# A change to a kernel

A Trainium2 kernel in raw Bass. Each change is traced through the code before it is run; then its result is given, and at the end why.

## The inputs

From the reference program:

~~~python
D_MODEL = 1024
BATCH = 1
SEQ = 256
DEPTH = 1
DEC_BATCH = 8
DEC_SEQ = 8
PAST_LEN = 2048
PAGE_SIZE = 128
HEAD_DIM = 64
N_Q_HEADS = 8
N_KV_HEADS = 2
GROUP = N_Q_HEADS // N_KV_HEADS
ATTN_WIDTH = N_Q_HEADS * HEAD_DIM
KV_WIDTH = N_KV_HEADS * HEAD_DIM
WINDOW = 128
ROPE_THETA = 500000.0
ROPE_DIM = HEAD_DIM // 4
CONV_WIDTH = D_MODEL - ATTN_WIDTH
CONV_K = 31
MIX_WIDTH = ATTN_WIDTH + CONV_WIDTH
IN_WIDTH = ATTN_WIDTH + 2 * KV_WIDTH + 2 * CONV_WIDTH
N_EXPERTS = 32
TOP_K = 4
D_FF = D_MODEL
SWIGLU_LIMIT = 7.0
SWIGLU_ALPHA = 1.702
MOE_BLOCK = 256
RMS_EPS = 1e-5
LN_EPS = 1e-5
kernel_name = "hymba_swa_sink_conformer_conv_moe_step"
_drawn_inputs = setup_inputs
def setup_inputs(seed: int = 0) -> dict:
    key = jax.random.key(seed)
    ks = jax.random.split(key, 24)
    f32 = jnp.float32
    nrm = lambda k, shape, s: jax.random.normal(k, shape, f32) * s
    return {
        "x_prompt": nrm(ks[0], (BATCH, SEQ, D_MODEL), 1.0),
        "x_sample": nrm(ks[1], (DEC_BATCH, DEC_SEQ, D_MODEL), 1.0),
        "cache_k": nrm(ks[2], (DEPTH, DEC_BATCH, WINDOW, N_KV_HEADS, HEAD_DIM), 1.0),
        "cache_v": nrm(ks[3], (DEPTH, DEC_BATCH, WINDOW, N_KV_HEADS, HEAD_DIM), 1.0),
        "state_conv": nrm(ks[4], (DEPTH, DEC_BATCH, CONV_K - 1, CONV_WIDTH), 0.5),
        "attn_norm_g": 1.0 + nrm(ks[5], (DEPTH, D_MODEL), 0.01),
        "w_in": nrm(ks[6], (DEPTH, D_MODEL, IN_WIDTH), D_MODEL ** -0.5),
        "attn_sinks": nrm(ks[7], (DEPTH, N_Q_HEADS), 0.5),
        "conv_w": nrm(ks[8], (DEPTH, CONV_K, CONV_WIDTH), CONV_K ** -0.5),
        "conv_b": nrm(ks[9], (DEPTH, CONV_WIDTH), 0.01),
        "conv_ln_g": 1.0 + nrm(ks[10], (DEPTH, CONV_WIDTH), 0.01),
        "conv_ln_b": nrm(ks[11], (DEPTH, CONV_WIDTH), 0.01),
        "w_out": nrm(ks[12], (DEPTH, MIX_WIDTH, D_MODEL), MIX_WIDTH ** -0.5),
        "ffn_norm_g": 1.0 + nrm(ks[13], (DEPTH, D_MODEL), 0.01),
        "router_w": nrm(ks[14], (DEPTH, D_MODEL, N_EXPERTS), D_MODEL ** -0.5),
        "router_b": nrm(ks[15], (DEPTH, N_EXPERTS), 0.01),
        "w1": nrm(ks[16], (DEPTH, N_EXPERTS, D_MODEL, 2 * D_FF), D_MODEL ** -0.5),
        "b1": nrm(ks[17], (DEPTH, N_EXPERTS, 2 * D_FF), 0.01),
        "w2": nrm(ks[18], (DEPTH, N_EXPERTS, D_FF, D_MODEL), D_FF ** -0.5),
        "b2": nrm(ks[19], (DEPTH, N_EXPERTS, D_MODEL), 0.01),
        "final_norm_g": 1.0 + nrm(ks[20], (D_MODEL,), 0.01),
    }
def setup_inputs(seed=0):
    import zlib
    import numpy as np
    out = dict(_drawn_inputs(seed))
    spreads = {}
    factors = {'attn_sinks': 8.0, 'b1': 8.0, 'b2': 8.0, 'final_norm_g': 5.882}
    for name, (base, spread) in spreads.items():
        noise = np.random.default_rng([zlib.crc32(name.encode()), seed]).standard_normal(out[name].shape)
        drawn = base * np.exp(spread * noise) if base else spread * noise
        out[name] = __import__('jax').numpy.asarray(drawn.astype(out[name].dtype))
    for name, factor in factors.items():
        out[name] = (out[name] * factor).astype(out[name].dtype)
    return out
~~~

## The kernel

This version passes the check below. Parts that the changes do not touch are left out, as marked.

~~~python
from contextlib import ExitStack
import concourse.bass as bass
from concourse import mybir
F32 = mybir.dt.float32
U32 = mybir.dt.uint32
I32 = mybir.dt.int32
ALU = mybir.AluOpType
ACT = mybir.ActivationFunctionType
AX = mybir.AxisListType
P = 128
D = 1024
KD = D // P
NT = 3
TOK = 320
TPAD = NT * P
PROMPT = 256
NB = 8
NS = 8
W = 128
HD = 64
G = 4
# ... lines 22 to 25 left out
E = 32
F = 1024
FT = F // P
SLOTS = 64
TOPK = 4
XB = 4
MAXB = 54
MAGIC = 1.5 * 2.0 ** 23
HALF = 0.5 - 1.0 / 128
ORDER = (2, 0, 1)
# ... lines 36 to 38 left out
C_ID, C_UP, C_ONE, C_ROT, C_IS = 0, 128, 256, 384, 512
C_IM = 640
C_IE = C_IM + MAXB
C_TK = C_IE + E
C_PAD = C_TK + NT
C_S1 = C_PAD + NT + 1
C_SG = C_S1 + 1
C_E32 = C_SG + G
C_N = C_E32 + E + 1
# ... lines 48 to 59 left out
GATE, LIN, MIX = 0, 1, 2
SWITCH = 24
def tables():
# ... lines 63 to 88 left out
    pos = np.concatenate([np.arange(PROMPT), np.tile(2048 + np.arange(NS), NB)]).astype(np.float32)
# ... lines 90 to 92 left out
    scale = HD ** -0.5
# ... lines 94 to 112 left out
def hybrid_step(nc, x_prompt, x_sample, cache_k, cache_v, state_conv, attn_norm_g, w_in, attn_sinks,
# ... lines 114 to 116 left out
    with ExitStack() as ctx:
# ... lines 118 to 121 left out
        def bc(ap, n):
            return ap.unsqueeze(len(ap.shape)).to_broadcast([*ap.shape, n])
# ... lines 124 to 152 left out
        C = sb("C", [P, C_N])
        ident = C[:, C_ID:C_ID + P]
        ones = C[:, C_ONE:C_ONE + P]
        X = sb("X", [P, NT, D])
        XT = sb("XT", [P, KD, TPAD])
        mixT = XT
        M1 = sb("M1", [P, 2752])
        A = M1[:, 0:A_N]
        kv = M1[:, 1344:2112].rearrange("p (i n) -> p i n", i=NT)
        sg = M1[:, 2112:2752].rearrange("p (j t) -> p j t", j=2)
        H = [M1[:, 0:1024], M1[:, 1024:2048]]
        hTr = sb("hTr", [P, KD, P])
        ct_out = hTr[:, :, :].rearrange("p k t -> p (k t)")
        junk2 = M1[:, 2112:2752].bitcast(mybir.dt.bfloat16)[:, 0:D]
        par = sb("par", [P, 28])
        cwT = sb("cwT", [P, CJ, TAPS])
        b1q = sb("b1q", [P, 512])
        rw = sb("rw", [P, KD, E])
# ... lines 171 to 173 left out
        ssq, var, std, rstd = (small[:, 3 * n:3 * n + 3] for n in range(4))
# ... lines 175 to 178 left out
        cnt_i = sb("cnt_i", [1, 2 * E + 1], I32)
        stab = sb("stab", [P, MAXB], U32)
        ttab = sb("ttab", [P, MAXB + 2])
        wtab = sb("wtab", [P, MAXB + 2])
        gcol = sb("gcol", [P, 1], U32)
        XTf = XT[:, :, :].rearrange("p k t -> p (k t)")
        Xf = X[:, :, :].rearrange("p i n -> p (i n)")
        lg = M1[:, 2624:2720].rearrange("p (i e) -> p i e", i=NT)
        v8 = M1[:, 2720:2744].rearrange("p (i k) -> p i k", i=NT)
        i8 = sb("i8", [P, NT, 8], U32)
        idf = XTf[:, 120:132].rearrange("p (i k) -> p i k", i=NT)
        ge = XTf[:, 132:144].rearrange("p (i k) -> p i k", i=NT)
        gs = XTf[:, 144:147]
        mk = XTf[:, 148:160].rearrange("p (k i) -> p k i", k=TOPK)
        sk = XTf[:, 160:172].rearrange("p (k i) -> p k i", k=TOPK)
        oh = XTf[:, 192:576].rearrange("p (k i e) -> p k i e", k=TOPK, i=NT)
# ... lines 195 to 205 stand in the diff
        gate, lin = Xf[:, 1536:2048], Xf[:, 2048:2560]
        sig = Xf[:, 2560:3072]
        ysb = XTf[:, 0:512]
        swi = XTf[:, 512:1024]
        act_h = XTf[:, 1024:1536]
        hT = XTf[:, 1536:2048].rearrange("p (s h t) -> p s h t", s=4, h=2)
        sel = XTf[:, 2048:2112]
        back = XTf[:, 2688:3072]
        fin = WA[:, 0:3072].rearrange("p (i n) -> p i n", i=NT)
        junk = WA[:, 6144:9216].rearrange("p (i n) -> p i n", i=NT)
        gfin = M1[:, 0:1024]
        gfin2 = M1[:, 1024:1536]
        sel_ids = M1[:, 1536:1920]
        pair = M1[:, 1920:2048]
        b2q = hTr[:, 0:4, :].rearrange("p k t -> p (k t)")
        GT = M1[:, 2112:2112 + TPAD]
        PS = ctx.enter_context(nc.psum_tensor("PS", [P, 8, 512], F32))
# ... lines 223 to 228 left out
        w1_in = [[sem(f"w1_in{u}{c}") for c in range(4)] for u in range(2)]
        w2_in = [sem("w2_in0"), sem("w2_in1")]
        tail_in = sem("tail_in")
        out_done, new_out, y_out = sem("out_done"), sem("new_out"), sem("y_out")
        h_out = [sem(f"h_out{i}") for i in range(NT)]
        names = ("pads rstd_ok xna_ok early_tp st_tp par_ok st_ok pad_ok ssq_ok ssqv_ok var_ok std_ok xn_ok xt_tp xt_v xt_a ug_done sg_ok a_ok "
# ... lines 235 to 241 stand in the diff
        w1_used = [sem(f"w1_used{c}") for c in range(4)]
        g_ready, sig_ready = sem("g_ready"), sem("sig_ready")
        w2_used = [sem(f"w2_used{c}") for c in range(2)]
        h_ready, htp_ready, hT_ready = sem("h_ready"), sem("htp_ready"), sem("hT_ready")
        sel_ready, y_ready, back_ready, combined = sem("sel_ready"), sem("y_ready"), sem("back_ready"), sem("combined")
        b1_in, vstep, turn, b2_in = (sem(n) for n in ("b1_in", "vstep", "turn", "b2_in"))
# ... lines 248 to 271 left out
        def rows_of(k):
            o = 256 * chunk_of(k) + k // 4
            return slice(o, o + 255, 2)
# ... lines 275 to 290 left out
        OB = [(3, 4), (5, 6)]
        LATE = 7
# ... lines 293 to 295 left out
        def _(sp):
            for i in range(2):
                sp.dma_start(X[:, i, :], x_prompt[0, P * i:P * i + P, :]).then_inc(x_in[i], 16)
            sp.dma_start(X[0:64, 2, :], x_sample.rearrange("b t n -> (b t) n")).then_inc(x_in[2], 16)
            sp.dma_start(C[:, :], consts[:, 0:C_N]).then_inc(consts_in, 16)
# ... lines 301 to 316 left out
            for h in range(2):
                sp.dma_start(wout[64 * h:64 * h + 64, G:KD, :],
# ... lines 319 to 321 left out
            for n, (dst_p, dst_s) in enumerate(((nk_p, nk_sv), (nv_p, nv_sv))):
# ... lines 323 to 332 left out
            sp.wait_ge(S["conv_ok"], CJ)
            sp.dma_start(wout[:, 0:G, :], w_out[0, 512:1024, :].rearrange("(j p) n -> p j n", p=P)).then_inc(wout2_in, 16)
            sp.wait_ge(S["o_done"], 6)
            load_w1(sp, 0, 0, range(3, 4))
            load_w1(sp, 1, 1, range(3, 4))
            sp.wait_ge(S["mixc_ok"], CJ)
# ... lines 339 to 357 stand in the diff
                    for c in range(4):
                        sp.wait_ge(w1_used[c], end)
                        load_w1(sp, u, 2 * i + u + 2, [c])
                    for c in range(2):
                        sp.wait_ge(w2_used[c], end)
                        load_w2(sp, 2 * i + u + 1, [c])
            for e in range(SWITCH, E - 1):
                end = sp.value_load(cnt_i[0:1, E + e + 1:E + e + 2], min_val=1, max_val=MAXB - 2)
# ... lines 366 to 383 left out
        def _(act):
            step = [0]
            def own(ins):
                step[0] += 1
                ins.then_inc(S["act"], 1)
                act.wait_ge(S["act"], step[0])
# ... lines 390 to 393 left out
            for n, i in enumerate((0, 2)):
                act.wait_ge(x_in[i], 16)
                act.activation(XTf[:, 0:1024], X[:, i, :], ACT.Square, accum_out=ssq[:, i:i + 1]).then_inc(S["ssq_ok"], 1)
# ... lines 397 to 400 left out
            act.activation(xn[:, 2, :], X[:, 2, :], ACT.Copy, scale=rstd[:, 2:3]).then_inc(S["xna_ok"], 1)
            act.wait_ge(S["early_tp"], 1)
            act.copy(par[:, :], PS[:, 7, 0:28]).then_inc(S["par_ok"], 1)
            act.wait_ge(S["par_ok"], 1)
            for k in range(1, KD, 2):
                act.wait_ge(S["xt_tp"], k + 1)
                act.activation(XT[:, k, :], PS[:, k, 0:TPAD], ACT.Copy, scale=par[:, k:k + 1]).then_inc(S["xt_a"], 1)
            act.wait_ge(S["st_tp"], 1)
            act.copy(cwT[:, :, :], PS[:, 4, 0:CJ * TAPS].rearrange("p (j t) -> p j t", j=CJ)).then_inc(S["par_ok"], 1)
# ... lines 410 to 413 left out
            for j in range(CJ - 1):
# ... lines 415 to 417 left out
                act.activation(sg[:, j % 2, :], PS[:, UG[j][1], 0:TOK], ACT.Sigmoid).then_inc(S["sg_ok"], 1)
            act.wait_ge(S["kv_done"], 1)
            act.copy(kv[:, :, :], KVP).then_inc(S["kv_ok"], 1)
# ... lines 421 to 425 left out
            act.copy(kT, PS[:, 0, 0:TPAD]).then_inc(S["kT_ok"], 1)
            for g in range(G):
                act.wait_ge(S["rot_done"], g + 1)
                act.copy(qT[:, g, :], PS[:, 3 + g, 0:PROMPT])
                act.copy(qS[:, :, g, :], PS[:, 3 + g, PROMPT:TOK].rearrange("p (b t) -> p b t", b=NB)).then_inc(S["qT_ok"], 1)
# ... lines 431 to 445 left out
            def turned(n0, n1):
                for n in range(n0, n1):
                    turned_p(act, act.copy, n).then_inc(S["pt_ok"], 1)
# ... lines 449 to 458 left out
            act.activation(sg[:, 1, :], PS[:, UG[3][1], 0:TOK], ACT.Sigmoid).then_inc(S["sg_ok"], 1)
# ... lines 460 to 464 left out
            act.copy(mixT[:, 0:G, 0:W], PS[:, LATE, :].rearrange("p (g t) -> p g t", g=G)).then_inc(S["o_ok"], 1)
            turned(4, 8)
            act.wait_ge(S["ct_tp"], 1)
            act.copy(ct_out[0:CTX, 0:512], PS[0:CTX, 5, :]).then_inc(S["ct_ok"], 1)
            act.wait_ge(S["ct_tp"], 2)
            act.copy(ct_out[0:64, 512:1024], PS[0:64, 6, :]).then_inc(S["ct_ok"], 1)
            act.wait_ge(S["o_done"], 4)
            act.copy(mixT[:, 0:G, W:2 * W], PS[:, 1, :].rearrange("p (g t) -> p g t", g=G)).then_inc(S["o_ok"], 1)
            act.wait_ge(S["o_done"], 6)
            for q in range(2):
                t0 = PROMPT + 32 * q
                act.copy(mixT[:, 0:G, t0:t0 + 32].rearrange("p g (b t) -> p b g t", b=4),
                         PS[:, LATE, P * q:P * q + P].rearrange("p (b g t) -> p b g t", b=4, g=G)).then_inc(S["o_ok"], 1)
# ... lines 478 to 484 left out
            for j in range(CJ):
                act.wait_ge(S["z_ok"], j + 1)
                act.activation(mixT[:, G + j, 0:TOK], yc[:, j, :], ACT.Silu, scale=par[:, 12 + j:13 + j],
                               bias=par[:, 16 + j:17 + j]).then_inc(S["mixc_ok"], 1)
            for n, i in enumerate(ORDER):
                act.wait_ge(S["x2_ok"], 2 * n + 2)
                act.activation(junk2, X[:, i, :], ACT.Square, accum_out=ssq[:, i:i + 1]).then_inc(S["ssq2_ok"], 1)
                act.wait_ge(S["var2_ok"], n + 1)
# ... lines 493 to 506 stand in the diff
                act.activation(sig, gate, ACT.Sigmoid, scale=ALPHA).then_inc(sig_ready, 1)
                for c in range(2):
                    act.wait_ge(htp_ready, 2 * m + c + 1)
                    act.copy(hT[:, 2 * c:2 * c + 2], PS[:, c, 0:256].rearrange("p (s h t) -> p s h t", s=2, h=2))\
                        .then_inc(hT_ready, 1)
                act.wait_ge(w2_used[1], m + 1)
                act.copy(ysb, PS[:, MIX, :]).then_inc(y_ready, 1)
            act.activation(idle, ones[:, 0:1], ACT.Sqrt)
            act.wait_ge(acc_done, 1)
            act.activation(junk[:, 2, 0:512], PS[:, LATE, :], ACT.Square, accum_out=ssq[:, 2:3]).then_inc(fssq, 1)
            act.wait_ge(pair_done, 1)
            act.activation(std[:, 2:3], PS[:, GATE, 0:1], ACT.Sqrt, scale=1.0 / D, bias=eps).then_inc(fstd, 1)
            for i in range(2):
                act.wait_ge(acc_done, i + 2)
                act.activation(junk[:, i, :].rearrange("p (h n) -> p h n", h=2), PS[:, OB[i][0]:OB[i][0] + 2, :], ACT.Square,
                               accum_out=ssq[:, i:i + 1]).then_inc(fssq, 1)
                act.wait_ge(fssq, i + 2)
                act.activation(std[:, i:i + 1], ssq[:, i:i + 1], ACT.Sqrt, scale=1.0 / D, bias=eps).then_inc(fstd, 1)
        @block.tensor
        def _(pe):
            mm = nc.tensor.matmul
            tp = nc.tensor.transpose
            def keep_clock(n, bank):
                for _ in range(n):
                    mm(PS[:, bank, :], ident, b1q[:, :], start=True, stop=True)
            def turn_rows(n):
                if n:
                    pe.wait_ge(S["hT_ok"], 2 * n)
                for s in range(2):
                    pe.wait_ge(S["x2_ok"], 2 * n + s + 1)
                    for k in range(s, KD, 2):
                        last = tp(PS[:, s, P * (k // 2):P * (k // 2) + P], X[:, ORDER[n], rows_of(k)], ident)
                    last.then_inc(S["h_tp"], 1)
            def logits(n):
                o = E * ORDER[n]
                for s in range(2):
                    pe.wait_ge(S["hT_ok"], 2 * n + s + 1)
                    for k in range(s, KD, 2):
                        last = mm(PS[:, 2, o:o + E], hTr[:, k, :], rw[:, 2 * chunk_of(k) + k // 4, :], start=(k == 0), stop=(k == KD - 1))
                last.then_inc(S["lg_done"], 1)
            def turn_x():
                for k in range(4):
                    o = 256 * (k % 2) + k // 2
                    last = tp(PS[:, LIN, P * k:P * k + P], xg[:, o:o + 255:2], ident)
                last.then_inc(xtp_ready, 1)
            def combine(tiles):
                for i in tiles:
                    if i == 2:
                        last = mm(PS[:, LATE, :], back[:, 2 * P:3 * P], ysb, start=False, stop=True, skip_group_check=True)
                    else:
                        for n in range(2):
                            hp = slice(64 * n, 64 * n + 64)
                            last = mm(PS[:, OB[i][n], :], back[hp, P * i:P * i + P], ysb[hp, :], start=False, stop=True,
                                      skip_group_check=True)
# ... lines 561 to 595 left out
            pe.wait_ge(S["xt_v"], KD // 2)
            pe.wait_ge(S["xt_a"], KD // 2)
# ... lines 598 to 629 left out
            for g in range(G):
                pe.wait_ge(S["rq_ok"], min(g + 2, G))
                mm(PS[:, 3 + g, 0:TOK], ident, q_sb[:, g, :], start=True, stop=False)
                mm(PS[:, 3 + g, 0:TOK], C[:, C_ROT:C_ROT + P], rq_sb[:, g, :], start=False, stop=True).then_inc(S["rot_done"], 1)
# ... lines 634 to 720 left out
            for n in range(2):
                values(n, LATE, True, True).then_inc(S["o_done"], 1)
# ... lines 723 to 736 left out
            for n in range(6, 8):
# ... lines 738 to 741 left out
                for q in range(2):
                    mm(PS[hp, LATE, P * q:P * q + P], kv[0:64, 2, P + 64 * h:P + 64 * h + 64],
                       SALL[0:64, o + 256 + P * q:o + 256 + P * q + P], start=True, stop=False, skip_group_check=True)
                    for b in range(4):
                        last = mm(PS[hp, LATE, P * q + 32 * b:P * q + 32 * b + 32], cv_rows[:, 4 * q + b, 64 * h:64 * h + 64],
                                  SALL[:, o + P * q + 32 * b:o + P * q + 32 * b + 32], start=False, stop=(b == 3),
                                  skip_group_check=True)
# ... lines 749 to 760 left out
            for j in range(CJ):
                pe.wait_ge(S["sq_ok"], j + 1)
                mm(PS[:, 0, 0:TOK], ones, sg[:, j % 2, :], start=(j == 0), stop=(j == CJ - 1)).then_inc(S["ln2"], 1)
# ... lines 764 to 768 left out
            conv = range(G, KD)
# ... lines 770 to 773 left out
            logits(0)
            turn_rows(1)
            out_projection(1, conv, [0]).then_inc(S["op_done"], 1)
            logits(1)
            out_projection(1, conv, [1]).then_inc(S["op_done"], 1)
            turn_rows(2)
# ... lines 780 to 828 stand in the diff
                    for s in range(2):
                        if s == LIN:
                            pe.wait_ge(xT_ready, m + 1)
                        for n in range(2):
                            rows32 = slice(E * (2 * s + n), E * (2 * s + n) + E)
                            mm(PS[64 * n:64 * n + 64, s, :], sel[rows32, :], b1q[rows32, :], start=True, stop=False)
                    for c in range(4):
                        pe.wait_ge(w1_in[u][c], 16 * i + 16)
                        for k in range(2):
                            o = SLOTS * (4 * k + 2 * (c % 2) + c // 2)
                            for s in range(2):
                                for n in range(2):
                                    q = 2048 * k + 1024 * s + 512 * n
                                    last = mm(PS[64 * n:64 * n + 64, s, :], xTe[:, o:o + SLOTS],
# ... lines 843 to 847 left out
                    for c in range(2):
                        pe.wait_ge(h_ready, 2 * m + c + 1)
                        for s in range(2):
                            o = 2 * c + s
                            last = tp(PS[:, c, P * s:P * s + P], act_h[:, o:o + 509:4], ident)
                        last.then_inc(htp_ready, 1)
                    for h in range(2):
                        pe.wait_ge(w2_in[h], 16 * (2 * i + u) + 16)
                        for s in range(4):
                            if h == 0 and s % 2 == 0:
                                pe.wait_ge(hT_ready, 2 * m + s // 2 + 1)
                            for n in range(2):
                                last = mm(PS[64 * n:64 * n + 64, MIX, :], hT[:, s, h, :], w2buf[:, 4 * h + s, 512 * n:512 * n + 512],
# ... lines 861 to 871 stand in the diff
            total = pe.value_load(cnt_i[0:1, 2 * E:2 * E + 1], min_val=E, max_val=MAXB - 2)
            pe.wait_ge(y_ready, total + 1)
            pe.wait_ge(back_ready, total + 1)
            pe.wait_ge(tail_in, 16 * 4)
            for i in (2, 0, 1):
                combine([i]).then_inc(acc_done, 1)
                if i == 0:
                    pe.wait_ge(fssq, 1)
                    mm(PS[:, GATE, 0:1], pair, ssq[:, 2:3], start=True, stop=True).then_inc(pair_done, 1)
        @block.vector
        def _(dve):
            v = nc.vector
            step = [0]
            def own(ins):
                step[0] += 1
                ins.then_inc(S["vec"], 1)
                dve.wait_ge(S["vec"], step[0])
            v.memset(X[64:128, 2, :], 0.0).then_inc(S["pads"], 1)
# ... lines 890 to 892 left out
            v.scalar_tensor_tensor(XTf[:, 1024:2048], X[:, 1, :], 1.0, X[:, 1, :], ALU.mult, ALU.mult, accum_out=ssq[:, 1:2])\
# ... lines 894 to 896 left out
            v.tensor_scalar(var, ssq, 1.0 / D, EPS, ALU.mult, ALU.add).then_inc(S["var_ok"], 1)
            dve.wait_ge(S["std_ok"], 1)
            v.reciprocal(rstd, std).then_inc(S["rstd_ok"], 1)
            dve.wait_ge(S["rstd_ok"], 1)
            dve.wait_ge(x_in[0], 16)
            for i in range(2):
                v.tensor_scalar(xn[:, i, :], X[:, i, :], rstd[:, i:i + 1], None, ALU.mult).then_inc(S["xn_ok"], 1)
            dve.wait_ge(S["par_ok"], 1)
            for k in range(0, KD, 2):
                dve.wait_ge(S["xt_tp"], k + 1)
                v.tensor_scalar(XT[:, k, :], PS[:, k, 0:TPAD], par[:, k:k + 1], None, ALU.mult).then_inc(S["xt_v"], 1)
# ... lines 908 to 911 left out
            def gated(j):
# ... lines 913 to 915 left out
                v.tensor_tensor(aS[:, j, :, CTX:CTX + NS], PS[:, up, PROMPT:TOK].rearrange("p (b t) -> p b t", b=NB),
                                sg[:, j % 2, PROMPT:TOK].rearrange("p (b t) -> p b t", b=NB), ALU.mult).then_inc(S["a_ok"], 1)
            def taps(j, t0, t1):
                for t in range(t0, t1):
                    pin, sin = aP[:, j, t:t + PROMPT], aS[:, j, :, t:t + NS]
                    w = cwT[:, j, t:t + 1]
                    if t == 0:
                        bias = par[:, 8 + j:9 + j]
                        dve.wait_ge(S["a_ok"], j + 1)
                        v.tensor_scalar(yc[:, j, 0:PROMPT], pin, w, bias, ALU.mult, ALU.add).then_inc(conv_step[j], 1)
                        v.tensor_scalar(ys[:, j], sin, w, bias, ALU.mult, ALU.add).then_inc(conv_step[j], 1)
# ... lines 927 to 933 left out
            def rotated(g):
                dve.wait_ge(S["q_done"], g + 1)
                v.tensor_tensor(rq_sb[:, g, :], PS[:, 2 + g, 0:TOK], A[:, A_SIN:A_SIN + TOK], ALU.mult)
                v.tensor_tensor(q_sb[:, g, :], PS[:, 2 + g, 0:TOK], A[:, A_COS:A_COS + TOK], ALU.mult).then_inc(S["rq_ok"], 1)
            def scores(g):
# ... lines 939 to 947 left out
                v.tensor_tensor(s, src, mask, ALU.add).then_inc(S["s_evac"], 1)
# ... lines 949 to 952 left out
                v.tensor_scalar(nm[:, g, 0:R], mx[:, g, 0:R], -1.0, None, ALU.mult).then_inc(S["nm_ok"], 1)
            def shares(g):
# ... lines 955 to 957 left out
                v.reciprocal(den[:, g, 0:R], den[:, g, 0:R]).then_inc(S["den_ok"], 1)
                if g in (2, 3):
                    s = SALL[:, o:o + R * K].rearrange("p (r k) -> p r k", r=R)
                    dve.wait_ge(S["den_ok"], g + 1)
                    v.tensor_tensor(s, s, bc(den[:, g, 0:R], K), ALU.mult).then_inc(S["p_ok"], 1)
# ... lines 963 to 1011 left out
            v.tensor_scalar(sg[:, 0, :], PS[:, 0, 0:TOK], 1.0 / CW, EPS, ALU.mult, ALU.add).then_inc(S["lnv_ok"], 1)
# ... lines 1013 to 1015 left out
            for j in range(CJ):
                v.tensor_tensor(yc[:, j, :], yc[:, j, :], sg[:, 1, :], ALU.mult).then_inc(S["z_ok"], 1)
            dve.wait_ge(new_out, 16 * OUTS)
            def scored(n):
                i = ORDER[n]
                dve.wait_ge(S["lg_done"], n + 1)
                own(v.scalar_tensor_tensor(lg[:, i, :], PS[:, 2, E * i:E * i + E], rstd[:, i:i + 1], rb[:, :], ALU.mult, ALU.add))
            def top(n):
                i = ORDER[n]
                own(v.max(v8[:, i, :], lg[:, i, :]))
                own(v.max_index(i8[:, i, :], v8[:, i, :], lg[:, i, :]))
                own(v.tensor_copy(idf[:, i, :], i8[:, i, 0:TOPK]))
                if i == 2:
                    own(v.tensor_scalar(idf[:, i, :], idf[:, i, :], C[:, C_PAD + i:C_PAD + i + 1], None, ALU.add))
                own(v.tensor_tensor(oh[:, :, i, :], C[:, C_IE:C_IE + E].unsqueeze(1).to_broadcast([P, TOPK, E]),
                                    bc(idf[:, i, :], E), ALU.is_equal))
                last = v.tensor_reduce(Mm[:, i, :], oh[:, :, i, :].rearrange("p k e -> p e k"), AX.X, ALU.add)
                if n == 0:
                    own(last)
                    v.memset(cum[:, 2, :], 0.0)
                    v.tensor_copy(cum[:, 0, :], Mm[:, 2, :])
                elif n == 1:
                    own(last)
                    v.tensor_tensor(cum[:, 1, :], Mm[:, 2, :], Mm[:, 0, :], ALU.add)
                    own(v.tensor_tensor(cum[:, 3, :], Mm[:, 2, :], Mm[:, 0, :], ALU.add))
                    v.memset(minus, -MAGIC).then_inc(S["m_ok"], 1)
                else:
                    last.then_inc(S["m_ok"], 1)
            def residual(n, s):
                i = ORDER[n]
                dve.wait_ge(S["op_done"], 2 * n + s + 1)
                cols = slice(512 * s, 512 * s + 512)
                if i == 2:
                    v.tensor_copy(X[0:64, i, cols], PS[64 * s:64 * s + 64, LATE, :]).then_inc(S["x2_ok"], 1)
                else:
                    v.tensor_tensor(X[:, i, cols], PS[:, OB[i][s], :], X[:, i, cols], ALU.add).then_inc(S["x2_ok"], 1)
            def gained(n, s):
                dve.wait_ge(S["h_tp"], 2 * n + s + 1)
                if n:
                    dve.wait_ge(S["lg_done"], n)
                v.tensor_tensor(hTr[:, s::2, :], PS[:, s, :].rearrange("p (k t) -> p k t", k=4), bc(par[:, 20 + s:28:2], P), ALU.mult)\
                    .then_inc(S["hT_ok"], 1)
            def root(n):
                i = ORDER[n]
                dve.wait_ge(S["ssq2_ok"], n + 1)
                v.tensor_scalar(var[:, i:i + 1], ssq[:, i:i + 1], 1.0 / D, EPS, ALU.mult, ALU.add).then_inc(S["var2_ok"], 1)
            def scale(n):
                i = ORDER[n]
                dve.wait_ge(S["std2_ok"], n + 1)
# ... lines 1065 to 1073 stand in the diff
            residual(1, 0)
            gained(0, 0)
            gained(0, 1)
            scale(0)
            normed(0)
            residual(1, 1)
# ... lines 1080 to 1084 left out
            scale(1)
            normed(1)
            residual(2, 0)
            scored(1)
            top(1)
            residual(2, 1)
            gained(2, 0)
            gained(2, 1)
            root(2)
            scale(2)
# ... lines 1095 to 1151 stand in the diff
                with dve.Fori(0, nblk) as b:
                    m = at + b
                    dve.wait_ge(w1_used[3], m + 1)
                    v.tensor_scalar(gate, PS[:, GATE, :], LIMIT, None, ALU.min).then_inc(g_ready, 1)
                    for c in range(2):
                        v.tensor_scalar(part_of(lin, c), part_of(PS[:, LIN, :], c), LIMIT, -LIMIT, ALU.min, ALU.max)\
                            .then_inc(vstep, 1)
                    dve.wait_ge(sig_ready, m + 1)
                    v.tensor_tensor(swi, gate, sig, ALU.mult).then_inc(vstep, 1)
                    for c in range(2):
                        dve.wait_ge(vstep, 3 * m + 3)
                        v.scalar_tensor_tensor(part_of(act_h, c), part_of(lin, c), 1.0, part_of(swi, c), ALU.add, ALU.mult)\
# ... lines 1164 to 1166 left out
                    v.tensor_scalar(back, sel_ids, ttab[:, bass.ds(m, 1)], wtab[:, bass.ds(m, 1)], ALU.is_equal, ALU.mult)\
                        .then_inc(back_ready, 1)
                    dve.wait_ge(xtp_ready, m + 2)
                    gain_x()
                v.tensor_copy(sel, C[:, bass.ds(e + C_E32 + 1, 1)].to_broadcast([P, SLOTS])).then_inc(sel_ready, 1)
            dve.wait_ge(fstd, 1)
            own(v.reciprocal(rstd[:, 2:3], std[:, 2:3]))
            v.scalar_tensor_tensor(fin[:, 2, 0:512], PS[:, LATE, :], rstd[:, 2:3], gfin2, ALU.mult, ALU.mult).then_inc(y_ok, 1)
            for i in range(2):
                dve.wait_ge(fstd, i + 2)
                own(v.reciprocal(rstd[:, i:i + 1], std[:, i:i + 1]))
                v.scalar_tensor_tensor(fin[:, i, :].rearrange("p (h n) -> p h n", h=2), PS[:, OB[i][0]:OB[i][0] + 2, :],
                                       rstd[:, i:i + 1], gfin.rearrange("p (h n) -> p h n", h=2), ALU.mult, ALU.mult).then_inc(y_ok, 1)
        @block.gpsimd
        def _(pool):
# ... lines 1182 to 1192 left out
            cs, sn = (A[:, o:o + 24].rearrange("p (i d) -> p i d", i=NT).unsqueeze(2).to_broadcast([P, NT, 2, 8]) for o in (A_CK, A_SK))
            for n, (a, c) in enumerate(((x1, cs), (x2, sn), (x2, cs), (x1, sn))):
                g.tensor_tensor(krt[:, n], a, c, ALU.mult).then_inc(S["pool"], 1)
            pool.wait_ge(S["pool"], 4)
            g.tensor_tensor(x1, krt[:, 0], krt[:, 1], ALU.subtract).then_inc(S["pool"], 1)
            pool.wait_ge(S["pool"], 5)
            g.tensor_tensor(x2, krt[:, 2], krt[:, 3], ALU.add).then_inc(S["krot_ok"], 1)
            for j in range(CJ):
                pool.wait_ge(S["a_ok"], j + 1)
# ... lines 1202 to 1210 stand in the diff
            def gather(column):
# ... lines 1212 to 1233 stand in the diff
        "w1", "b1", "w2", "b2", "final_norm_g"]
_OUTS = [(1, PROMPT, D), (NB, NS, D), (1, 1, W, 2, HD), (1, 1, W, 2, HD), (1, 1, CTX, CW),
         (1, NB, W, 2, HD), (1, NB, W, 2, HD), (1, NB, CTX, CW)]
def kernel(**inputs):
    import numpy as _np
    import concourse.bacc as _bacc
# ... lines 1240 to 1248 left out
    for i, shape in enumerate(_OUTS):
        args.append(nc.dram_tensor(f"out_{i}_dram", shape, F32, kind="ExternalOutput").ap())
    args.append(nc.dram_tensor("h_rows", (TPAD, D), F32, kind="Internal").ap())
# ... lines 1252 to 1254 left out
~~~

## The check

Each version is built for the chip and then run in the instruction-level simulator with its race detector on. The run must end, and the outputs must be finite and agree with the reference within bounds. A version can fail by a data race, a semaphore race, a deadlock, NaN or inf, wrong values, a read of memory that it has not written, or a refusal by the build. The simulator fills memory that was never written with NaN and refuses most reads of bytes that still belong to an earlier tile. The race detector takes semaphore waits and drains, with what follows from them, as order. Queue order serves between TensorE's matmuls and transposes, except in the row-tile case below; on another engine it does not order a compute instruction's write after an earlier compute instruction's read, whatever the distance. It also counts as data races, when nothing orders them, two engines on one PSUM bank and 32-partition quadrant, reads included; two matmuls from different row tiles of one tiling mode into one bank and quadrant; and two Pool instructions in which different Q7 cores both read or both write the same 16 partitions, the cores being counted from each operand's start partition. A wait on an engine's compute instruction covers its earlier compute instructions. Most reads of SBUF or PSUM bytes last written under another tensor's name are refused, padding included.

## Change 1, to the kernel above

~~~diff
--- before.py
+++ after.py
@@ -195,11 +195,15 @@
         tmp4 = XTf[:, 576:960].rearrange("p (k i e) -> p k i e", k=TOPK, i=NT)
         Mm = XTf[:, 960:1056].rearrange("p (i e) -> p i e", i=NT)
         pos = XTf[:, 1056:1152].rearrange("p (i e) -> p i e", i=NT)
-        Gg = XTf[:, 1152:1248].rearrange("p (i e) -> p i e", i=NT)
-        cum = XTf[:, 2600:2600 + (NT + 1) * E].rearrange("p (i e) -> p i e", i=NT + 1)
-        nb, inc, back_first, minus = (XTf[:, 1440 + 32 * n:1472 + 32 * n] for n in range(4))
-        ohm = XTf[:, 1600:1600 + 12 * MAXB].rearrange("p (k i m) -> p k i m", k=TOPK, i=NT)
-        rhs = Xf[:, 0:24 * MAXB].rearrange("p (k i v m) -> p k i v m", k=TOPK, i=NT, v=2)
+        Gg = M1[:, 2496:2592].rearrange("p (i e) -> p i e", i=NT)
+        cum = XTf[:, 1248:1248 + (NT + 1) * E].rearrange("p (i e) -> p i e", i=NT + 1)
+        nb, inc, back_first, minus = (XTf[:, 2112 + 32 * n:2144 + 32 * n] for n in range(4))
+        ohm = XTf[:, 1376:1376 + 12 * MAXB].rearrange("p (k i m) -> p k i m", k=TOPK, i=NT)
+        hTf = hTr[:, :, :].rearrange("p k t -> p (k t)")
+        tok_m = XTf[:, 2240:2240 + 12 * MAXB].rearrange("p (k i m) -> p k i m", k=TOPK, i=NT)
+        gate_m = hTf[:, 0:12 * MAXB].rearrange("p (k i m) -> p k i m", k=TOPK, i=NT)
+        pick = hTf[:, 648:648 + NT * SLOTS].rearrange("p (i s) -> p i s", i=NT)
+        mrs = hTf[:, 840:840 + NT]
         ohs = M1[:, 1024:1792].rearrange("p (k i s) -> p k i s", k=TOPK, i=NT)
         xg = Xf[:, 0:512]
         xTe = Xf[:, 1024:1536]
@@ -235,7 +239,7 @@
                  "conv_ok kv_done kv_ok q_done rot_done rq_ok qT_ok krot_ok kT_tp kT_ok kc_tp kc_ok s_done s_evac nm_ok "
                  "exp_ok den_ok p_ok pa_ok pt_done pt_ok o_done o_ok ln1 xc_ok sq_ok ln2 lnv_ok lns_ok z_ok mixc_ok "
                  "ct_tp ct_ok op_done x2_ok ssq2_ok var2_ok std2_ok h_ok h_tp hT_ok hT_used lg_done lgs_ok d_ok ge_ok m_ok g_ok rk_done an_ok "
-                 "res_done ohm_ok rhs_ok route_ok stab_ok tab_done tab_ok gt_tp gt_ok vec act pool").split()
+                 "res_ok pick_ok xg_done xg_ok cnt_ok oh_ok gg_step gates_ok ohm_ok rhs_ok route_ok stab_ok tab_done tab_ok gt_tp gt_ok vec act pool").split()
         S = {n: sem(n) for n in names}
         conv_step = [sem(f"conv_step{j}") for j in range(CJ)]
         xg_ready, pool_step, xtp_ready, xT_ready = sem("xg_ready"), sem("pool_step"), sem("xtp_ready"), sem("xT_ready")
@@ -339,19 +343,18 @@
             load_w1(sp, 0, 0, range(2, 3))
             sp.wait_ge(S["op_done"], 2 * NT)
             load_w2(sp, 0)
-            sp.wait_ge(S["lg_done"], NT)
+            sp.wait_ge(S["tab_done"], 1)
             for q in range(4):
                 n = q % 2
                 sp.dma_start(b2q[E * q:E * q + E, :], b2[0, :, 512 * n:512 * n + 512]).then_inc(b2_in, 16)
             for i in range(NT):
                 sp.wait_ge(h_out[i], 16)
-            sp.wait_ge(xtp_ready, 1)
             sp.dma_start(gfin, final_norm_g.partition_broadcast(P)).then_inc(tail_in, 16)
             for n in range(2):
                 sp.dma_start(gfin2[64 * n:64 * n + 64, :], final_norm_g[512 * n:512 * n + 512].partition_broadcast(64))\
                     .then_inc(tail_in, 16)
             sp.dma_start(M1[:, 1536:2048], consts[:, C_SEL:C_ALL]).then_inc(tail_in, 16)
-            sp.wait_ge(S["tab_ok"], 5)
+            sp.wait_ge(S["cnt_ok"], 3)
             with sp.Fori(0, SWITCH // 2) as i:
                 for u in range(2):
                     end = sp.value_load(cnt_i[0:1, bass.ds(2 * i + (E + u + 1), 1)], min_val=1, max_val=MAXB - 2)
@@ -493,14 +496,23 @@
                 act.activation(std[:, i:i + 1], var[:, i:i + 1], ACT.Sqrt).then_inc(S["std2_ok"], 1)
             act.wait_ge(S["d_ok"], 1)
             act.activation(ge, ge, ACT.Exp).then_inc(S["ge_ok"], 1)
-            act.wait_ge(S["res_done"], 1)
+            i = ORDER[2]
+            act.wait_ge(h_out[ORDER[0]], 16)
+            act.activation(H[0], X[:, i, :], ACT.Copy, scale=rstd[:, i:i + 1]).then_inc(S["h_ok"], 1)
+            for i in range(2):
+                act.wait_ge(S["x2_ok"], 2 * i + 4)
+                for n in range(2):
+                    act.copy(PS[:, OB[i][n], :], X[:, i, 512 * n:512 * n + 512]).then_inc(S["res_ok"], 1)
+            act.wait_ge(S["xg_done"], 1)
+            act.wait_ge(S["res_ok"], 4)
+            act.copy(xg, PS[:, MIX, :]).then_inc(S["xg_ok"], 1)
             act.wait_ge(S["ohm_ok"], 1)
             for i in range(NT):
-                last = act.activation(rhs[:, :, i, 0, :], ohm[:, :, i, :], ACT.Copy, scale=C[:, C_TK + i:C_TK + i + 1])
+                last = act.activation(tok_m[:, :, i, :], ohm[:, :, i, :], ACT.Copy, scale=C[:, C_TK + i:C_TK + i + 1])
             last.then_inc(S["rhs_ok"], 1)
             act.wait_ge(S["gt_tp"], 1)
-            act.copy(GT, PS[:, MIX, 0:TPAD]).then_inc(S["gt_ok"], 1)
-            act.wait_ge(S["tab_ok"], 5)
+            act.copy(GT, PS[:, GATE, 0:TPAD]).then_inc(S["gt_ok"], 1)
+            act.wait_ge(S["cnt_ok"], 3)
             total = act.value_load(cnt_i[0:1, 2 * E:2 * E + 1], min_val=E, max_val=MAXB - 2)
             with act.Fori(0, total) as m:
                 act.wait_ge(g_ready, m + 1)
@@ -780,49 +792,52 @@
             logits(2)
             pe.wait_ge(S["m_ok"], 1)
             mm(PS[:, 0, 0:E * (NT + 1)], ones, cum[:, :, :].rearrange("p i e -> p (i e)"), start=True, stop=False, skip_group_check=True)
-            def residual(i):
-                for n in range(2):
-                    last = mm(PS[:, OB[i][n], :], ident, X[:, i, 512 * n:512 * n + 512], start=True, stop=True)
-                return last
             pe.wait_ge(S["m_ok"], 2)
             mm(PS[:, 0, E * NT:E * (NT + 1)], ones, Mm[:, ORDER[-1], :], start=False, stop=False, skip_group_check=True)
             mm(PS[:, 0, 0:E * NT], C[:, C_UP:C_UP + P], Mm[:, :, :].rearrange("p i e -> p (i e)"), start=False, stop=True,
                skip_group_check=True).then_inc(S["rk_done"], 1)
-            residual(0)
-            residual(1).then_inc(S["res_done"], 1)
-            keep_clock(1, MIX)
+            pe.wait_ge(S["pick_ok"], 1)
+            for i in ORDER:
+                for h in range(2):
+                    last = mm(PS[64 * h:64 * h + 64, MIX, :], pick[:, i, :], X[:, i, 512 * h:512 * h + 512],
+                              start=(i == ORDER[0]), stop=(i == ORDER[-1]))
+            last.then_inc(S["xg_done"], 1)
+            pe.wait_ge(S["xg_ok"], 1)
+            turn_x()
+            pe.wait_ge(S["g_ok"], 1)
+            pe.wait_ge(S["ohm_ok"], 1)
+            for i in range(NT):
+                for q in range(4):
+                    last = mm(PS[E * q:E * q + E, GATE, P * i:P * i + P], Gg[:, i, :], ident, start=True, stop=True)
+            last.then_inc(S["gt_tp"], 1)
             pe.wait_ge(S["rhs_ok"], 1)
             for n in range(TOPK * NT):
                 k, i = n // NT, n % NT
                 if n % (2 * NT) == 0:
                     pe.wait_ge(S["route_ok"], k // 2 + 1)
-                for h in range(2):
-                    last = mm(PS[64 * h:64 * h + 64, 1, 0:2 * MAXB], ohs[:, k, i, :], rhs[:, k, i, :, :].rearrange("p v m -> p (v m)"),
-                              start=(n == 0), stop=(n == TOPK * NT - 1))
+                for v, of in enumerate((tok_m, gate_m)):
+                    for h in range(2):
+                        last = mm(PS[64 * h:64 * h + 64, MIX, MAXB * v:MAXB * v + MAXB], ohs[:, k, i, :], of[:, k, i, :],
+                                  start=(n == 0 and v == 0), stop=(n == TOPK * NT - 1 and v == 1),
+                                  skip_group_check=True)
             last.then_inc(S["tab_done"], 1)
-            pe.wait_ge(S["g_ok"], 1)
-            for i in range(NT):
+            pe.wait_ge(S["gt_ok"], 1)
+            pe.wait_ge(S["res_ok"], 4)
+            def biases():
+                pe.wait_ge(b2_in, 16 * 4)
                 for q in range(4):
-                    last = mm(PS[E * q:E * q + E, MIX, P * i:P * i + P], Gg[:, i, :], ident, start=True, stop=True)
-            last.then_inc(S["gt_tp"], 1)
-            pe.wait_ge(S["gt_ok"], 1)
-            pe.wait_ge(b2_in, 16 * 4)
-            for q in range(4):
-                i, n = q // 2, q % 2
-                rows32 = slice(E * q, E * q + E)
-                mm(PS[:, OB[i][n], :], GT[rows32, P * i:P * i + P], b2q[rows32, :], start=False, stop=True, skip_group_check=True)
-            for n in range(2):
-                rows32 = slice(E * n, E * n + E)
-                mm(PS[64 * n:64 * n + 64, LATE, :], GT[rows32, PROMPT:TOK], b2q[rows32, :], start=False, stop=True,
-                   skip_group_check=True)
-            pe.wait_ge(S["tab_ok"], 5)
-            def expert(i, u, first=False):
+                    i, n = q // 2, q % 2
+                    rows32 = slice(E * q, E * q + E)
+                    mm(PS[:, OB[i][n], :], GT[rows32, P * i:P * i + P], b2q[rows32, :], start=False, stop=True, skip_group_check=True)
+                for n in range(2):
+                    rows32 = slice(E * n, E * n + E)
+                    mm(PS[64 * n:64 * n + 64, LATE, :], GT[rows32, PROMPT:TOK], b2q[rows32, :], start=False, stop=True,
+                       skip_group_check=True)
+            pe.wait_ge(S["cnt_ok"], 3)
+            def expert(i, u):
                 e = 2 * i + u
                 nblk, at = (pe.value_load(cnt_i[0:1, o + e:o + e + 1] if isinstance(i, int) else cnt_i[0:1, bass.ds(o + e, 1)],
                                           min_val=lo, max_val=hi) for o, lo, hi in ((0, 1, XB + 1), (E, 0, MAXB - 3)))
-                if first:
-                    pe.wait_ge(xg_ready, 16)
-                    turn_x()
                 with pe.Fori(0, nblk) as b:
                     m = at + b
                     pe.wait_ge(sel_ready, 2 * i + u + 1)
@@ -861,11 +876,12 @@
                                           start=(s == 0 and h == 0), stop=(s == 3 and h == 1))
                         last.then_inc(w2_used[h], 1)
                         if h == 0:
-                            pe.wait_ge(xg_ready, 16 * m + 32)
+                            pe.wait_ge(xg_ready, 16 * m + 16)
                             pe.sem_inc(turned, 1)
                             turn_x()
-            for u in range(2):
-                expert(0, u, first=(u == 0))
+            expert(0, 0)
+            biases()
+            expert(0, 1)
             with pe.Fori(1, E // 2) as i:
                 for u in range(2):
                     expert(i, u)
@@ -1065,9 +1081,7 @@
                 own(v.reciprocal(rstd[:, i:i + 1], std[:, i:i + 1]))
             def normed(n):
                 i = ORDER[n]
-                if n == 2:
-                    dve.wait_ge(h_out[ORDER[0]], 16)
-                v.tensor_scalar(H[n % 2], X[:, i, :], rstd[:, i:i + 1], None, ALU.mult).then_inc(S["h_ok"], 1)
+                v.tensor_scalar(H[n], X[:, i, :], rstd[:, i:i + 1], None, ALU.mult).then_inc(S["h_ok"], 1)
             residual(0, 0)
             residual(0, 1)
             root(0)
@@ -1095,57 +1109,61 @@
             scored(2)
             top(2)
             v.tensor_tensor(ge, v8[:, :, 0:TOPK], v8[:, :, 0:1].to_broadcast([P, NT, TOPK]), ALU.subtract).then_inc(S["d_ok"], 1)
-            normed(2)
-            dve.wait_ge(S["ge_ok"], 1)
-            own(v.tensor_reduce(gs, ge, AX.X, ALU.add))
-            own(v.reciprocal(gs, gs))
-            own(v.tensor_tensor(ge, ge, bc(gs, TOPK), ALU.mult))
-            own(v.tensor_scalar(ge[:, 2, :], ge[:, 2, :], C[:, C_PAD + NT:C_PAD + NT + 1], None, ALU.mult))
+            def gain_x():
+                v.tensor_tensor(xTe.rearrange("p (k s) -> p k s", k=KD), PS[:, LIN, :].rearrange("p (k s) -> p k s", k=KD),
+                                bc(par[:, 20:28], SLOTS), ALU.mult).then_inc(xT_ready, 1)
+            dve.wait_ge(S["m_ok"], 2)
+            own(v.tensor_tensor(mrs, Mm[:, :, 0], rstd, ALU.mult))
             def per_choice(ap):
                 return ap.unsqueeze(1).to_broadcast([P, TOPK, *ap.shape[1:]])
             dve.wait_ge(S["rk_done"], 1)
+            for i in range(NT):
+                last = v.tensor_scalar(pick[:, i, :], C[:, C_IS:C_IS + SLOTS], PS[:, 0, E * i:E * i + 1], mrs[:, i:i + 1],
+                                       ALU.is_equal, ALU.mult)
+            last.then_inc(S["pick_ok"], 1)
             own(v.tensor_scalar(nb, PS[:, 0, NT * E:(NT + 1) * E], 1.0, 1.0 / SLOTS, ALU.max, ALU.mult))
             own(v.tensor_scalar(nb, nb, HALF, MAGIC, ALU.add, ALU.add))
             own(v.tensor_tensor_scan(inc, nb, minus, 0.0, ALU.add, ALU.add))
             own(v.scalar_tensor_tensor(back_first, nb, MAGIC, inc, ALU.subtract, ALU.subtract))
             own(v.scalar_tensor_tensor(pos, back_first.unsqueeze(1).to_broadcast([P, NT, E]), -float(SLOTS),
                                        PS[:, 0, 0:NT * E].rearrange("p (i e) -> p i e", i=NT), ALU.mult, ALU.add))
-            own(v.tensor_tensor(tmp4, oh, per_choice(pos), ALU.mult))
+            v.tensor_tensor(tmp4, oh, per_choice(pos), ALU.mult).then_inc(S["oh_ok"], 1)
+            dve.wait_ge(S["ge_ok"], 1)
+            own(v.tensor_reduce(gs, ge, AX.X, ALU.add))
+            dve.wait_ge(S["oh_ok"], 1)
             own(v.tensor_reduce(sk, tmp4[:, :, :, :], AX.X, ALU.add))
+            own(v.reciprocal(gs, gs))
             own(v.tensor_scalar(mk, sk, 1.0 / SLOTS, HALF, ALU.mult, ALU.subtract))
+            own(v.tensor_tensor(ge, ge, bc(gs, TOPK), ALU.mult))
             own(v.tensor_scalar(mk, mk, MAGIC, MAGIC, ALU.add, ALU.subtract))
+            v.tensor_scalar(ge[:, 2, :], ge[:, 2, :], C[:, C_PAD + NT:C_PAD + NT + 1], None, ALU.mult).then_inc(S["gates_ok"], 1)
             v.tensor_tensor(ohm, C[:, C_IM:C_IM + MAXB].unsqueeze(1).unsqueeze(1).to_broadcast([P, TOPK, NT, MAXB]),
                             bc(mk, MAXB), ALU.is_equal).then_inc(S["ohm_ok"], 1)
             own(v.scalar_tensor_tensor(sk, mk, -float(SLOTS), sk, ALU.mult, ALU.add))
             dve.wait_ge(h_out[ORDER[1]], 16)
             v.tensor_tensor(ohs, C[:, C_IS:C_IS + SLOTS].unsqueeze(1).unsqueeze(1).to_broadcast([P, TOPK, NT, SLOTS]),
                             bc(sk, SLOTS), ALU.is_equal)
-            dve.wait_ge(S["res_done"], 1)
+            dve.wait_ge(S["gates_ok"], 1)
             dve.wait_ge(S["ohm_ok"], 1)
             for k in range(0, TOPK, 2):
-                v.tensor_tensor(rhs[:, k:k + 2, :, 1, :], ohm[:, k:k + 2], bc(ge.rearrange("p i k -> p k i")[:, k:k + 2], MAXB), ALU.mult)\
+                v.tensor_tensor(gate_m[:, k:k + 2], ohm[:, k:k + 2], bc(ge.rearrange("p i k -> p k i")[:, k:k + 2], MAXB), ALU.mult)\
                     .then_inc(S["route_ok"], 1)
-            own(v.tensor_tensor(tmp4, oh, bc(ge.rearrange("p i k -> p k i"), E), ALU.mult))
-            v.tensor_reduce(Gg, tmp4[:, :, :, :].rearrange("p k i e -> p i e k"), AX.X, ALU.add).then_inc(S["g_ok"], 1)
-            dve.wait_ge(S["g_ok"], 1)
+            v.tensor_scalar(cnt_i[0:1, 0:E], nb[0:1, :], MAGIC, None, ALU.subtract).then_inc(S["cnt_ok"], 1)
+            v.tensor_scalar(cnt_i[0:1, E:2 * E], back_first[0:1, :], -1.0, None, ALU.mult).then_inc(S["cnt_ok"], 1)
+            v.tensor_copy(cnt_i[0:1, 2 * E:2 * E + 1], inc[0:1, E - 1:E]).then_inc(S["cnt_ok"], 1)
+            v.tensor_copy(sel, C[:, C_E32:C_E32 + 1].to_broadcast([P, SLOTS])).then_inc(sel_ready, 1)
+            dve.wait_ge(xtp_ready, 1)
+            gain_x()
             dve.wait_ge(S["tab_done"], 1)
-            v.tensor_scalar(stab[:, :], PS[:, 1, 0:MAXB], 2.0, C[:, C_S1:C_S1 + 1], ALU.mult, ALU.add).then_inc(S["stab_ok"], 1)
-            v.tensor_copy(wtab[:, 0:MAXB], PS[:, 1, MAXB:2 * MAXB]).then_inc(S["tab_ok"], 1)
-            v.tensor_copy(ttab[:, 0:MAXB], PS[:, 1, 0:MAXB]).then_inc(S["tab_ok"], 1)
-            v.tensor_scalar(cnt_i[0:1, 0:E], nb[0:1, :], MAGIC, None, ALU.subtract).then_inc(S["tab_ok"], 1)
-            v.tensor_scalar(cnt_i[0:1, E:2 * E], back_first[0:1, :], -1.0, None, ALU.mult).then_inc(S["tab_ok"], 1)
-            v.tensor_copy(cnt_i[0:1, 2 * E:2 * E + 1], inc[0:1, E - 1:E]).then_inc(S["tab_ok"], 1)
-            dve.wait_ge(S["tab_ok"], 5)
+            v.tensor_scalar(stab[:, :], PS[:, MIX, 0:MAXB], 2.0, C[:, C_S1:C_S1 + 1], ALU.mult, ALU.add).then_inc(S["stab_ok"], 1)
+            v.tensor_copy(wtab[:, 0:MAXB], PS[:, MIX, MAXB:2 * MAXB]).then_inc(S["tab_ok"], 1)
+            v.tensor_copy(ttab[:, 0:MAXB], PS[:, MIX, 0:MAXB]).then_inc(S["tab_ok"], 1)
+            dve.wait_ge(S["tab_ok"], 2)
             v.memset(back, 0.0).then_inc(back_ready, 1)
             v.memset(ysb, 0.0).then_inc(y_ready, 1)
-            v.tensor_copy(sel, C[:, C_E32:C_E32 + 1].to_broadcast([P, SLOTS])).then_inc(sel_ready, 1)
+            dve.wait_ge(S["cnt_ok"], 3)
             def part_of(ap, c):
                 return ap.rearrange("p (j c s) -> p c j s", c=2, s=2)[:, c]
-            def gain_x():
-                v.tensor_tensor(xTe.rearrange("p (k s) -> p k s", k=KD), PS[:, LIN, :].rearrange("p (k s) -> p k s", k=KD),
-                                bc(par[:, 20:28], SLOTS), ALU.mult).then_inc(xT_ready, 1)
-            dve.wait_ge(xtp_ready, 1)
-            gain_x()
             with dve.Fori(0, E) as e:
                 nblk = dve.value_load(cnt_i[0:1, bass.ds(e, 1)], min_val=1, max_val=XB + 1)
                 at = dve.value_load(cnt_i[0:1, bass.ds(E + e, 1)], min_val=0, max_val=MAXB - 3)
@@ -1202,9 +1220,20 @@
                 g.tensor_copy(a_new[:, j, :].rearrange("p (b t) -> p b t", b=NB), aS[:, j, :, CTX:CTX + NS]).then_inc(S["an_ok"], 1)
             pool.wait_ge(out_done, 16 * 3)
             pool.sem_inc(turn, 1)
-            for n, i in enumerate(ORDER):
+            def write_h(n):
+                i = ORDER[n]
                 pool.wait_ge(S["h_ok"], n + 1)
                 pool.dma_start(h_dram[P * i:P * i + P, :], H[n % 2]).then_inc(h_out[i], 16)
+            write_h(0)
+            write_h(1)
+            pool.wait_ge(S["oh_ok"], 1)
+            pool.wait_ge(S["gates_ok"], 1)
+            g.tensor_tensor(oh, oh, bc(ge.rearrange("p i k -> p k i"), E), ALU.mult).then_inc(S["gg_step"], 1)
+            pool.wait_ge(S["gg_step"], 1)
+            g.tensor_tensor(oh[:, 0:2], oh[:, 0:2], oh[:, 2:4], ALU.add).then_inc(S["gg_step"], 1)
+            pool.wait_ge(S["gg_step"], 2)
+            g.tensor_tensor(Gg, oh[:, 0], oh[:, 1], ALU.add).then_inc(S["g_ok"], 1)
+            write_h(2)
             for i in range(NT):
                 pool.wait_ge(h_out[i], 16)
             hmax = pool.to_reg(2 * TOK - 1)
@@ -1212,22 +1241,20 @@
                 g.indirect_dma_start(out=xg, out_offset=None, in_=h_halves,
                                      in_offset=bass.IndirectOffsetOnAxis(ap=column, axis=0),
                                      bounds_check=hmax, oob_is_err=False).then_inc(xg_ready, 16)
+            pool.wait_ge(S["cnt_ok"], 3)
+            total = pool.value_load(cnt_i[0:1, 2 * E:2 * E + 1], min_val=E, max_val=MAXB - 2)
+            pool.wait_ge(xtp_ready, 1)
             pool.wait_ge(S["stab_ok"], 1)
-            gather(stab[:, 0:1])
-            pool.wait_ge(S["tab_ok"], 5)
-            total = pool.value_load(cnt_i[0:1, 2 * E:2 * E + 1], min_val=E, max_val=MAXB - 2)
-            pool.wait_ge(xg_ready, 16)
-            pool.wait_ge(xtp_ready, 1)
             gather(stab[:, 1:2])
             with pool.Fori(0, total) as m:
-                pool.wait_ge(xg_ready, 16 * m + 32)
+                pool.wait_ge(xg_ready, 16 * m + 16)
                 pool.wait_ge(xtp_ready, m + 2)
                 pool.sem_inc(turn, 1)
                 g.tensor_copy(gcol[:, :], stab[:, bass.ds(m + 2, 1)]).then_inc(turn, 1)
                 pool.wait_ge(turn, 2 * m + 3)
                 pool.sem_inc(pool_step, 1)
                 gather(gcol[:, 0:1])
-            pool.wait_ge(xg_ready, 16 * total + 32)
+            pool.wait_ge(xg_ready, 16 * total + 16)
             pool.sem_inc(pool_step, 1)
 _INS = ["x_prompt", "x_sample", "cache_k", "cache_v", "state_conv", "attn_norm_g", "w_in", "attn_sinks",
         "conv_w", "conv_b", "conv_ln_g", "conv_ln_b", "w_out", "ffn_norm_g", "router_w", "router_b",
~~~

### Trace

1. Diff hunks, in order.
 - Views: `Gg` to M1 2496:2592, `cum` to XTf 1248:1376, `nb/inc/back_first/minus` to XTf 2112:2240, `ohm` to XTf 1376:2024, `tok_m` XTf 2240:2888. `gate_m` hTf 0:648, `pick` 648:840, `mrs` 840:843. `rhs` goes.
 - Semaphores: `res_done` out; `res_ok pick_ok xg_done xg_ok cnt_ok oh_ok gg_step gates_ok` in.
 - SP: b2q load waits `tab_done`; `xtp_ready` wait dropped; loop waits `cnt_ok` 3.
 - ACT: third H, residual copies into OB banks, `xg` copy, `tok_m`, GT from GATE.
 - PE: one-hot gather into MIX, turn, Gg into GATE, tables into MIX, biases after expert (0,0), `xg_ready` counts lower by 16.
 - DVE: `normed(2)` gone, `pick`, gates reordered, counts and sel earlier, tables last.
 - Pool: Gg from in-place `oh`, first gather dropped.

2. Is `cum` written while PE still reads mixT there? Columns 1248:1376 are k=3, tokens 96..223. `top(0)` writes `cum[:, 2, :]` at 1312:1344, tokens 160..191, a tile 1 column. The exact place of `top(0)` and the attention part of `out_projection` are left out. Printed evidence: unchanged `oh[:, :, 2, :]` reaches 544:576, which is k=1 tokens 160..191, also tile 1, also in `top(0)`. The conv passes printed use `range(G, KD)`, so k<4 belongs to an earlier pass. The order cannot be proved from the printed lines, but they show no conflict. `minus` at 2208:2240 is k=5, tokens 288..319: tile 2, the first projected. `nb` to `back_first` touch tile 1 tokens, but only after `rk_done`.

3. hTf reuse. `mrs` and `pick` overwrite hTr, which `logits(2)` reads. `scored(2)` waits `lg_done` 3 before them on DVE, so the reads have ended. The b2q DMA overwrites hTf 0:512, part of `gate_m`; SP waits `tab_done`, after the last table matmul.

4. Values of the first gather. `PS[:, 0, E*i]` is the zero-based rank in expert 0, since `HALF` rounds sk=0 and 63 to block 0 and 64 to block 1. `back_first[0]` is nb0 minus inc0, zero. `pick` is (slot == rank) times `Mm[:, :, 0] * rstd`, so ranks above 63 and unselected tokens give zero. `mrs` waits `m_ok` 2 and is `own`ed. MIX rows 64h+s receive half h of the token, the layout that `stab = 2*t + C_S1` gathers. Empty slots are zeros, finite, with table weight zero. The pointer scalar in PSUM is fp32 like `mrs`; the Trainium skill on VectorE requires one dtype for two pointer scalars.

5. Bank 2 in turn: logits, pick, tables, expert output. Pick follows `pick_ok`, after the last `scored`. Tables follow `xg_ok`, after ACT's read. DVE's `stab/wtab/ttab` read follows `tab_done`. Could an expert overwrite MIX first, with `tab_ok` gone from PE? The first MIX matmul waits `hT_ready`, from ACT on `htp_ready`, from PE on `h_ready`, from DVE's `act_h`, issued after those reads and the `tab_ok` 2 wait. The chain closes it.

6. Table flags. `start` is only n=0, v=0, for each h. It clears bits over the bank for that half's quadrants; the first v=1 matmul then overwrites columns 54:108 with clear bits, and everything later adds. No second start clears a partial sum.

7. OB banks are now filled by ACT, which sets no bits. PSUM in the Trainium skill states that a matmul without `first_mm` adds onto engine data where the bit is set. The out-projection had written whole banks, as `residual` reads all 512 columns of `PS[:, OB[i][s], :]`; no printed start touches banks 3 to 6 afterwards. ACT waits `x2_ok` 4 then 6, so DVE's reads are over, and PE waits `res_ok` 4. LATE already held its residual.

8. Is `xg` (X[:,0,0:512]) overwritten too soon? ACT waits `xg_done` for PE's X reads and `res_ok` 4 for its own copies. DVE's `normed(1)` precedes `pick_ok`. `xTe` covers X[:,1]: DVE waits `xtp_ready` 1, from PE after `xg_ok`, which covers ACT's H[0] and residual reads.

9. Gather counts. One gather before the loop gives 16. PE at m=0 waits 16, at m=5 waits 96, at m=total-1 waits 16*total. Pool at m waits 16m+16 and `xtp_ready` m+2, then issues; 1+total gathers end at 16*total+16. Each is issued after the previous full count, so no increments mix.

10. H and pool. `h_ok` 1 and 2 come from DVE, 3 from ACT. ACT's comes after `d_ok`, which follows `normed(1)`, and after `h_out[2]`, freeing H[0]. Pool writes H 0 and 1 before waiting `gates_ok`; DVE needs only `h_out[0]` after issuing it. No cycle. Pool's `oh` update waits `oh_ok`, so DVE's `tmp4` read is done; each further step waits `gg_step`. All operands start at partition 0. `Gg` overlies `junk2` (M1 2112:2624), whose last write precedes `std2_ok`, hence `oh_ok`.

11. Does `ysb` memset (XTf 0:512) meet pool's `oh` or `ge` reads? PE waits `g_ok` before the tables, so `tab_done` covers them. `back` meets `tok_m` at 2688:2888; also after `tab_done`. ohm against `hT`: ACT's write waits `htp_ready`, downstream of `rhs_ok` and `route_ok`.

12. GATE: Gg transposes follow `g_ok`, after `pos` read bank 0 through `oh_ok`. Experts write GATE after `gt_ok`. LIN waits `xT_ready`.

13. gfin2 and consts DMAs cover `ohs` (M1 1024:1792). With the `xtp_ready` wait gone, `tab_done` orders them after PE's last read.

14. Biases after expert (0,0): adjacent matmuls hit OB from 64-row tiles (`combine`) and 32-row tiles, different tiling modes; the two LATE biases use separate quadrants. `b2_in` needs only `tab_done`. Counts: `cnt_ok` gets exactly three increments, and every printed waiter asks for 3.

15. Deadlock walk: DVE's `xtp_ready` 1 needs `xg_ok`, needing ACT past `h_out[2]`, needing only pool's first write. PE's `g_ok` needs `gates_ok`, issued earlier. All drain.

16. No printed fault survives. The riskiest access is ACT seeding PSUM for start-less accumulation, closed by the full-bank out-projection bits and `pe.wait_ge(S["res_ok"], 4)`. The residual doubt is `cum` over mixT k=3, where deciding lines are left out. The forecast is a pass.

Verdict before the run: it passes the check (chance of passing: 80 in 100).

### Result

The version passed the check. It also gave the right result on a Trainium2 chip.

## Why change 1 passed

A near version failed with a data race:

~~~text
RaceCondition: Single-core race (core 0)
READ(XT) without proper synchronization with prior op WRITE(XT) which is DVE instruction #381, but this READ is only synchronized with DVE instructions through #380.
Prior Instruction I-2549 : DVE TensorReduce wait:S[vec]>=43 out=[dt.float32@XT_set+992:[[3072, 128], [1, 32]]] in=[dt.float32@XT_set+224:[[3072, 128], [1, 32], [96, 4]]] op=AluOpType.add axis=AxisListType.X  update:S[m_ok]++1
Current Instruction I-2551 : DVE TensorTensor out=[dt.float32@hTr_set+840:[[1024, 128], [1, 3]]] in=[dt.float32@XT_set+960:[[3072, 128], [32, 3]], dt.float32@small_set+9:[[160, 128], [1, 3]]] op=AluOpType.mult  update:S[vec]++1
~~~

From that version to this one:

~~~diff
--- before.py
+++ after.py
@@ -497,4 +497,7 @@
             act.wait_ge(S["d_ok"], 1)
             act.activation(ge, ge, ACT.Exp).then_inc(S["ge_ok"], 1)
+            i = ORDER[2]
+            act.wait_ge(h_out[ORDER[0]], 16)
+            act.activation(H[0], X[:, i, :], ACT.Copy, scale=rstd[:, i:i + 1]).then_inc(S["h_ok"], 1)
             for i in range(2):
                 act.wait_ge(S["x2_ok"], 2 * i + 4)
@@ -816,5 +819,6 @@
                     for h in range(2):
                         last = mm(PS[64 * h:64 * h + 64, MIX, MAXB * v:MAXB * v + MAXB], ohs[:, k, i, :], of[:, k, i, :],
-                                  start=(n == 0), stop=(n == TOPK * NT - 1), skip_group_check=True)
+                                  start=(n == 0 and v == 0), stop=(n == TOPK * NT - 1 and v == 1),
+                                  skip_group_check=True)
             last.then_inc(S["tab_done"], 1)
             pe.wait_ge(S["gt_ok"], 1)
@@ -1078,7 +1082,5 @@
             def normed(n):
                 i = ORDER[n]
-                if n == 2:
-                    dve.wait_ge(h_out[ORDER[0]], 16)
-                v.tensor_scalar(H[n % 2], X[:, i, :], rstd[:, i:i + 1], None, ALU.mult).then_inc(S["h_ok"], 1)
+                v.tensor_scalar(H[n], X[:, i, :], rstd[:, i:i + 1], None, ALU.mult).then_inc(S["h_ok"], 1)
             residual(0, 0)
             residual(0, 1)
@@ -1111,4 +1113,5 @@
                 v.tensor_tensor(xTe.rearrange("p (k s) -> p k s", k=KD), PS[:, LIN, :].rearrange("p (k s) -> p k s", k=KD),
                                 bc(par[:, 20:28], SLOTS), ALU.mult).then_inc(xT_ready, 1)
+            dve.wait_ge(S["m_ok"], 2)
             own(v.tensor_tensor(mrs, Mm[:, :, 0], rstd, ALU.mult))
             def per_choice(ap):
@@ -1152,5 +1155,4 @@
             dve.wait_ge(xtp_ready, 1)
             gain_x()
-            normed(2)
             dve.wait_ge(S["tab_done"], 1)
             v.tensor_scalar(stab[:, :], PS[:, MIX, 0:MAXB], 2.0, C[:, C_S1:C_S1 + 1], ALU.mult, ALU.add).then_inc(S["stab_ok"], 1)
~~~

The easiest place to break is the new early read `own(v.tensor_tensor(mrs, Mm[:, :, 0], rstd, ALU.mult))`. Its last producer is `top(2)`'s reduce into `Mm[:, 1, :]`, at XT 992:1024, since `ORDER[2]` is 1. In that branch the reduce is not `own`ed; it only does `last.then_inc(S["m_ok"], 1)`. The line that keeps it right is `dve.wait_ge(S["m_ok"], 2)`.

The near version lacks that wait. Its message names exactly this pair: I-2549, TensorReduce, out XT+992, updating `m_ok`; and I-2551, TensorTensor, in XT+960 with step 32 and count 3, out hTr+840, which is `mrs`. The read was synchronised through #380 only, one short of #381.

The rule comes from the message and the VectorE page: queue order does not make a same-engine read after a write safe. The page measures stale reads on trn2 between two consecutive operations, and one intervening operation removes them. Here the `ge` subtraction stands between the two; the run shows only the race detector's refusal, which takes waits and drains as order, and not a stale value. In the kernel before the change, the rank stage that uses these choices stood behind `dve.wait_ge(S["rk_done"], 1)`, which follows PE's wait on `m_ok` 2. The `mrs` read now stands ahead of that wait.

The near version also had `start=(n == 0)` for both `v`. By the PSUM page the second start would clear the first table's bits. Not run to that point.

The trace in hindsight. The forecast was right. Step 4 closed the tested read in half a sentence, "`mrs` waits `m_ok` 2", without naming the unowned reduce behind it; step 16 ranked the ACT seeding as riskiest instead. Step 6 closed another near-version flaw, the second start.

Step 2, "`nb` to `back_first` touch tile 1 tokens", is false: `back_first` is 2176:2208, tokens 256..287 of k=5, which is tile 2; only `nb` and `inc` lie in tile 1. Step 8, "`xTe` covers X[:,1]", is false: Xf 1024:1536 is `X[:, 1, 0:512]`; `gate` takes the rest.

Step 2's `cum` doubt rested on left-out lines, and step 7's whole-bank bits were inferred. The run shows no race for the first, and the right result on the chip supports the second.

To carry over. When a new instruction reads a buffer earlier than the old code did, find the semaphore that the last writer really increments and check for a wait on it before the read, even on the same VectorE queue.
